# A change to a kernel

A Trainium2 kernel in Tile. Each change is traced through the code before it is run; then its result is given, and at the end why.

## The inputs

From the reference program:

~~~python
D_MODEL = 1024
BATCH = 1
SEQ = 2048
DEPTH = 1
N_MEM = 256
MIX_WIDTH = D_MODEL
CONV_WIDTH = MIX_WIDTH // 2
CONV_GROUPS = 8
CONV_K = 3
GLA_HEADS = 4
GLA_DV = (MIX_WIDTH - CONV_WIDTH) // GLA_HEADS
GLA_DK = GLA_DV // 2
GLA_K_TOTAL = GLA_HEADS * GLA_DK
GLA_V_TOTAL = GLA_HEADS * GLA_DV
GLA_LOWRANK = 16
GLA_GATE_NORM = 16.0
GLA_CHUNK = 64
XA_HEADS = 4
XA_HEAD_DIM = D_MODEL // XA_HEADS
D_FF = 4 * D_MODEL
EPS = 1e-6
SPLITS = [CONV_WIDTH, CONV_WIDTH, CONV_WIDTH,
          GLA_K_TOTAL, GLA_K_TOTAL, GLA_V_TOTAL, GLA_V_TOTAL,
          GLA_LOWRANK, GLA_LOWRANK]
W_IN_COLS = int(sum(SPLITS))
kernel_name = "hybrid_conv_gla_memxattn_encoder_block"
_drawn_inputs = setup_inputs
def setup_inputs(seed: int = 0) -> dict:
    key = jax.random.key(seed)
    ks = jax.random.split(key, 24)
    L, D = DEPTH, D_MODEL
    nrm = lambda k, shape, fan_in: jax.random.normal(k, shape, jnp.float32) * (fan_in ** -0.5)
    gain = lambda k, shape: 1.0 + 0.01 * jax.random.normal(k, shape, jnp.float32)
    bias = lambda k, shape: 0.1 * jax.random.normal(k, shape, jnp.float32)
    return {
        "x": jax.random.normal(ks[0], (BATCH, SEQ, D), jnp.float32),
        "mem": jax.random.normal(ks[1], (BATCH, N_MEM, D), jnp.float32),
        "mix_norm": gain(ks[2], (L, D)),
        "w_in": nrm(ks[3], (L, D, W_IN_COLS), D),
        "conv_w": nrm(ks[4], (L, CONV_K, CONV_WIDTH), CONV_K),
        "conv_norm": gain(ks[5], (L, CONV_WIDTH)),
        "w_af": nrm(ks[6], (L, GLA_LOWRANK, GLA_K_TOTAL), GLA_LOWRANK),
        "b_af": bias(ks[7], (L, GLA_K_TOTAL)),
        "w_ab": nrm(ks[8], (L, GLA_LOWRANK, GLA_K_TOTAL), GLA_LOWRANK),
        "b_ab": bias(ks[9], (L, GLA_K_TOTAL)),
        "gla_norm": gain(ks[10], (L, GLA_DV)),
        "w_out": nrm(ks[11], (L, MIX_WIDTH, D), MIX_WIDTH),
        "xa_norm": gain(ks[12], (L, D)),
        "mem_norm": gain(ks[13], (L, D)),
        "w_xq": nrm(ks[14], (L, D, D), D),
        "w_xkv": nrm(ks[15], (L, D, 2 * D), D),
        "w_xo": nrm(ks[16], (L, D, D), D),
        "mlp_norm": gain(ks[17], (L, D)),
        "w_up": nrm(ks[18], (L, D, D_FF), D),
        "w_down": nrm(ks[19], (L, D_FF, D), D_FF),
        "final_norm": gain(ks[20], (D,)),
    }
def setup_inputs(seed=0):
    import zlib
    import numpy as np
    out = dict(_drawn_inputs(seed))
    spreads = {}
    factors = {'mix_norm': 4.293,
     'conv_norm': 8.0,
     'b_af': 5.133,
     'b_ab': 4.993,
     'gla_norm': 8.0,
     'xa_norm': 8.0,
     'mem_norm': 8.0,
     'mlp_norm': 7.247,
     'final_norm': 5.925}
    for name, (base, spread) in spreads.items():
        noise = np.random.default_rng([zlib.crc32(name.encode()), seed]).standard_normal(out[name].shape)
        drawn = base * np.exp(spread * noise) if base else spread * noise
        out[name] = __import__('jax').numpy.asarray(drawn.astype(out[name].dtype))
    for name, factor in factors.items():
        out[name] = (out[name] * factor).astype(out[name].dtype)
    return out
~~~

## The kernel

This version passes the check below.

~~~python
from contextlib import ExitStack
import numpy as np
import concourse.bass as bass
import concourse.tile as tile
from concourse import mybir
from concourse._compat import with_exitstack
F32 = mybir.dt.float32
F32R = mybir.dt.float32r
I32 = mybir.dt.int32
AF = mybir.ActivationFunctionType
ALU = mybir.AluOpType
AX = mybir.AxisListType
EngineType = mybir.EngineType
P = 128
S = 2048
D = 1024
KT = D // P
TB = 512
EPS = 1e-6
NMEM = 256
XH = 4
H = 4
FF = 4096
@with_exitstack
def block_kernel(ctx, tc, x, mem, wm, wv, wlg, wlog, wout, wxk, wxv, wxqT, wxo, wup, wdn,
                 vecs, ones, consts, out):
    nc = tc.nc
    cpool = ctx.enter_context(tc.tile_pool(name="cpool", bufs=1))
    big = ctx.enter_context(tc.tile_pool(name="big", bufs=1))
    psp = ctx.enter_context(tc.tile_pool(name="psp", bufs=8, space=bass.MemoryType.PSUM))
    dram = ctx.enter_context(tc.tile_pool(name="dram", bufs=1, space=bass.MemoryType.DRAM))
    NA, NG = 25, 8
    def A4(dt=F32, shape=(P, 1024)):
        return big.tile(list(shape), dt, tag="a", name="a4", bufs=NA)
    def G4(dt=F32, shape=(P, 1024)):
        return big.tile(list(shape), dt, tag="g", name="g4", bufs=NG)
    def ST(dt=F32, shape=(P, 2048)):
        return big.tile(list(shape), dt, tag="st", name="st", bufs=2)
    def RAW(shape=(P, 1024)):
        return big.tile(list(shape), F32, tag="raw", name="raw", bufs=3)
    def CV():
        return big.tile([P, 1028], F32, tag="cv", name="cv", bufs=3)
    def T2(dt=F32, shape=(P, 512)):
        return big.tile(list(shape), dt, tag="t2", name="t2", bufs=7)
    def GT(dt=F32, shape=(P, 512)):
        return big.tile(list(shape), dt, tag="gt", name="gt", bufs=8)
    def SM(n, dt=F32):
        return big.tile([P, 16], dt, tag="sm", name="sm", bufs=11)[:, :n]
    def GS(n, dt=F32):
        return big.tile([P, 16], dt, tag="gs", name="gs", bufs=9)[:, :n]
    def PS(shape=(P, 512)):
        return psp.tile(list(shape), F32, tag="ps", name="ps", bufs=4)
    def PG(shape=(P, 512)):
        return psp.tile(list(shape), F32, tag="pg", name="pg", bufs=4)
    cst = cpool.tile([P, 514], F32, name="cst")
    ident = cst[:, 0:128]
    maskf = cst[:, 128:256].bitcast(I32).unsqueeze(1).broadcast_to([P, 4, P])
    reset = cst[:, 256:512]
    sgn = cst[:, 512:513]
    nsgn = cst[:, 513:514]
    vec = cpool.tile([P, 59], F32, name="vec")
    nc.sync.dma_start(vec, vecs)
    g_mix, g_xa, g_mem, g_mlp = (vec[:, 8 * i:8 * i + 8] for i in range(4))
    g_conv, g_gla, cw, one16 = vec[:, 32:36], vec[:, 36:37], vec[:, 37:49], vec[:, 49:50]
    g_fin, onec = vec[:, 50:58], vec[:, 58:59]
    oneb = cpool.tile([P, 128], F32R, name="oneb")
    one = T2()[:, :P]
    nc.sync.dma_start(one, ones)
    nc.vector.tensor_copy(oneb, one)
    nhalf = cpool.tile([P, 16], F32, name="nhalf")
    nc.vector.memset(nhalf, -0.5)
    zq = [dram.tile([P, S], F32, name=f"zq{i}") for i in range(2)]
    zk = [dram.tile([P, S], F32, name=f"zk{i}") for i in range(2)]
    zv = dram.tile([S, 512], F32, name="zv")
    zg = dram.tile([S, 512], F32, name="zg")
    zy = [dram.tile([P, S], F32, name=f"zy{i}") for i in range(8)]
    zA = dram.tile([D, 1024], F32, name="zA")
    zO = dram.tile([1024, D], F32, name="zO")
    x1d = dram.tile([D, S], F32, name="x1d")
    x2d = dram.tile([D, S], F32, name="x2d")
    def in_order(first, then):
        tc.add_manual_dep(then.ins, first.ins.name,
                          mybir.DependencyInfo(mybir.DependencyClass.NoSync, mybir.DependencyReason.DATA),
                          reason="one table set at a time")
    def split(src, hi, lo):
        mark["act"] = nc.scalar.copy(hi, src)
        nc.vector.tensor_tensor(out=lo, in0=src, in1=hi.bitcast(F32), op=ALU.subtract)
    mark = {}
    def behind(*keys):
        st = ExitStack()
        for k in keys:
            st.enter_context(tc.issue_after(mark[k].ins))
        return st
    def load_w(ap, shape=(P, 1024), T=A4):
        r = RAW(shape)
        mark["dma"] = nc.sync.dma_start(r, ap)
        hi, lo = T(F32R, shape), T(F32R, shape)
        split(r, hi, lo)
        return hi, lo
    def load_st(ap, shape=(P, D)):
        r = RAW(shape)
        nc.sync.dma_start(r, ap)
        w = ST(F32R, (P, 2) + tuple(shape[1:]))
        split(r, w[:, 0], w[:, 1])
        return w[:, 0], w[:, 1]
    def mm3(ps, L, R, first, last):
        (lh, ll), (rh, rl) = L, R
        nc.tensor.matmul(ps, lh, rh, start=first, stop=False)
        nc.tensor.matmul(ps, lh, rl, start=False, stop=False)
        mark["pe"] = nc.tensor.matmul(ps, ll, rh, start=False, stop=last)
    def rstd_of(ss, n, cnt, SM=SM, eng=nc.gpsimd):
        v = SM(n)
        eng.tensor_scalar(out=v, in0=ss, scalar1=1.0 / cnt, scalar2=EPS, op0=ALU.mult, op1=ALU.add)
        r = SM(n)
        nc.gpsimd.tensor_tensor(out=r, in0=v, in1=nhalf[:, :n], op=ALU.pow)
        return r
    def rstd_col(sq, PT):
        m = sq.shape[-1] // P
        ps = PT()
        for i in range(m):
            nc.tensor.matmul(ps[:, i:i + 1], sq[:, i * P:(i + 1) * P], onec, start=True, stop=True)
        return rstd_of(ps[:, :m], m, D, eng=nc.vector)
    def to_rows(rc, PT):
        m = rc.shape[-1]
        r = PT()[:, :m * P]
        for i in range(m):
            nc.tensor.matmul(r[:, i * P:(i + 1) * P], rc[:, i:i + 1].broadcast_to([P, P]), ident,
                             start=True, stop=True)
        return r
    def load_T(src, b, kp, xs):
        for j in range(2):
            kt = 2 * kp + j
            nc.sync.dma_start(xs[:, j], src[kt * P:(kt + 1) * P, b * TB:(b + 1) * TB])
        return xs
    def fold(tiles, SQ, eng):
        acc = None
        for t in tiles:
            sq = SQ()
            nc.scalar.activation(sq, t, AF.Square)
            if acc is None:
                acc = sq
            else:
                eng.tensor_tensor(out=acc, in0=acc, in1=sq, op=ALU.add)
        eng.tensor_tensor(out=acc[:, 0], in0=acc[:, 0], in1=acc[:, 1], op=ALU.add)
        return acc[:, 0]
    A2 = lambda dt=F32: A4(dt, (P, 2, TB))
    def blk_op(blk, kt, c0=0, n=TB):
        hi, lo = blk[kt // 2]
        return hi[:, kt % 2, c0:c0 + n], lo[:, kt % 2, c0:c0 + n]
    def prep_load(src, b, XS):
        return [load_T(src, b, kp, XS(kp)) for kp in range(4)]
    def prep_step(res, gain, r, kp, xt):
        hi, lo = A2(F32R), A2(F32R)
        for j in range(2):
            kt = 2 * kp + j
            nc.vector.scalar_tensor_tensor(out=xt[:, j], in0=xt[:, j], scalar=gain[:, kt:kt + 1], in1=r,
                                           op0=ALU.mult, op1=ALU.mult)
        split(xt, hi, lo)
        res.append((hi, lo))
    save = cpool.tile([P, 4, 8], F32, name="save")
    lr = []
    carry = cpool.tile([64, 8], F32, name="carry")
    def mtiles(tiles, blks, ws=None):
        ws = ws or [load_w(wm[idx]) for idx, _ in tiles]
        for bi, blk in enumerate(blks):
            for w, (_, evac) in zip(ws, tiles):
                ps = PS()
                for kt in range(KT):
                    sl = slice(kt * P, (kt + 1) * P)
                    mm3(ps, (w[0][:, sl], w[1][:, sl]), blk_op(blk, kt), kt == 0, kt == KT - 1)
                evac(bi, ps)
    def qk(hf, blks, ws):
        t0 = hf * 1024
        for pr in range(2):
            for z, idx, sc in ((zk, 2 + pr, 1.0), (zq, pr, 0.125)):
                def ev(bi, ps, z=z, sc=sc):
                    t = T2()
                    nc.scalar.mul(t, ps, sc)
                    nc.sync.dma_start(z[pr][:, t0 + bi * TB:t0 + (bi + 1) * TB], t)
                mtiles([(idx, ev)], blks, ws)
                ws = None
    def token_major(w, blks, t, n):
        ps = PS()[:, :n]
        for kt in range(KT):
            j, k = kt // w[0], kt % w[0]
            mm3(ps, blk_op(blks[t // 4], kt, (t % 4) * P, P), (w[1][j][0][:, k], w[1][j][1][:, k]),
                kt == 0, kt == KT - 1)
        return ps
    def vg_store(hf, t, ps, z, c, func):
        st = T2()[:, :256]
        if func is AF.Copy:
            nc.vector.tensor_copy(st, ps)
        else:
            nc.scalar.activation(st, ps, func)
        tok = hf * 1024 + t * P
        nc.sync.dma_start(z[tok:tok + P, c * 256:(c + 1) * 256], st)
    def vg(hf, blks, cs, meanwhile=None):
        def load(i):
            z, c = cs[i]
            f = load_st if i % 2 else load_w
            return 4, [f(wv[0 if z is zv else 1, c, j], (P, 4, 256)) for j in range(2)]
        w, nxt = None, load(0)
        for i, (z, c) in enumerate(cs):
            w, nxt = nxt, load(i + 1) if i + 1 < len(cs) else None
            for t in range(8):
                ps = token_major(w, blks, t, 256)
                vg_store(hf, t, ps, z, c, AF.Copy if z is zv else AF.Silu)
                if meanwhile:
                    next(meanwhile, None)
    def lr_g(hf, blks):
        lr.append((A4(F32R, (64, 1024)), A4(F32R, (64, 1024))))
        first = [w[32:64, 0:1] for w in lr[hf]]
        if hf == 0:
            for w in first:
                nc.vector.memset(w.bitcast(F32), 0.0)
        else:
            nc.scalar.copy(first[0], carry[32:64, 0:1])
            nc.vector.tensor_tensor(out=first[1], in0=carry[32:64, 0:1], in1=first[0].bitcast(F32), op=ALU.subtract)
        w = 3, [load_w(wlg[:, 3 * j:min(3 * j + 3, KT)], (P, min(3, KT - 3 * j), 288), T=G4) for j in range(3)]
        for b in range(2):
            lt = T2(F32, (P, 4, 64))
            nc.vector.memset(lt, 0.0)
            for t in range(4):
                ps = token_major(w, blks, 4 * b + t, 288)
                vg_store(hf, 4 * b + t, ps[:, 32:288], zg, 0, AF.Silu)
                nc.vector.tensor_copy(lt[:, t].rearrange("p (a b) -> p a b", a=2)[:, :, 0:16],
                                      ps[:, 0:32].rearrange("p (a b) -> p a b", a=2))
            ps = PG()
            for t in range(4):
                nc.tensor.transpose(ps[:64, t * P:(t + 1) * P], lt[:, t], ident)
            c0 = b * TB
            n = TB if b == 0 else TB - 1
            for r0, c1, n in ((0, c0, TB), (32, c0 + 1, n)):
                h_, l_ = (a[r0:r0 + 32, c1:c1 + n] for a in lr[hf])
                nc.scalar.activation(h_, ps[r0:r0 + 32, :n], AF.Identity, bias=one16[r0:r0 + 32])
                nc.vector.scalar_tensor_tensor(out=l_, in0=ps[r0:r0 + 32, :n], scalar=one16[r0:r0 + 32],
                                               in1=h_.bitcast(F32), op0=ALU.add, op1=ALU.subtract)
            if hf == 0 and b == 1:
                nc.vector.tensor_copy(carry[32:64, 0:1], ps[32:64, TB - 1:TB])
    def conv(hf, blks, cs, ws=None, meanwhile=None):
        n0 = 1022 if hf == 0 else 1026
        off = 1 if hf == 0 else 3
        a0 = 0 if hf == 0 else 1022
        def group(c, ws):
            HP, T = CV(), CV()
            if hf == 0:
                nc.vector.memset(HP[:, 0:1], 0.0)
            else:
                nc.vector.tensor_copy(HP[:, 0:3], save[:, c, 0:3])
                nc.vector.memset(HP[:, 1027:1028], 0.0)
            def ev_c(bi, ps):
                nc.scalar.copy(HP[:, off + bi * TB:off + (bi + 1) * TB], ps)
            def ev_u(bi, ps):
                sl = HP[:, off + bi * TB:off + (bi + 1) * TB]
                nc.vector.tensor_tensor(out=sl, in0=ps, in1=sl, op=ALU.mult)
                if bi == 1:
                    taps()
            def taps():
                nc.vector.tensor_scalar_mul(T[:, :n0], HP[:, 0:n0], cw[:, 3 * c:3 * c + 1])
                for tap in (1, 2):
                    nc.vector.scalar_tensor_tensor(out=T[:, :n0], in0=HP[:, tap:tap + n0],
                                                   scalar=cw[:, 3 * c + tap:3 * c + tap + 1],
                                                   in1=T[:, :n0], op0=ALU.mult, op1=ALU.add)
                if hf == 0:
                    nc.vector.tensor_copy(save[:, c, 0:3], HP[:, 1022:1025])
                else:
                    nc.vector.tensor_tensor(out=T[:, 0:2], in0=T[:, 0:2], in1=save[:, c, 4:6], op=ALU.mult)
            held = []
            def ev_b(bi, ps):
                if hf == 0 and c == 3 and bi == 0:
                    held.append(ps)
                    return
                for bj, pb in enumerate(held + [ps], start=bi - len(held)):
                    if hf == 0:
                        n = TB if bj == 0 else TB - 2
                        sl = T[:, bj * TB:bj * TB + n]
                        if bj == 1:
                            nc.vector.tensor_copy(save[:, c, 4:6], pb[:, TB - 2:TB])
                    else:
                        n = TB
                        sl = T[:, 2 + bj * TB:2 + (bj + 1) * TB]
                    nc.vector.tensor_tensor(out=sl, in0=pb[:, :n], in1=sl, op=ALU.mult)
            tiles = [(4 + 3 * c, ev_c), (5 + 3 * c, ev_u), (6 + 3 * c, ev_b)]
            if hf == 0 and c == 3:
                mtiles(tiles, blks)
            else:
                for t in tiles:
                    mtiles([t], blks, ws)
                    ws = None
                    if meanwhile and c == cs[-1]:
                        next(meanwhile, None)
            return T
        for c in cs:
            T = group(c, ws if c == cs[0] else None)
            nc.sync.dma_start(zy[c][:, a0:a0 + n0], T[:, :n0])
    def gla_decay(h, res):
        pr, r0 = h // 2, (h % 2) * 64
        hs = slice(h * P, (h + 1) * P)
        Q, K = [G4(), G4()], [G4(), G4()]
        pm, pe, de = GS(16), GS(16), GS(16)
        res.append((Q, K, de))
        for hf in range(2):
            for bi in range(2):
                ps = PG()
                sl = slice(bi * TB, (bi + 1) * TB)
                mm3(ps, (wlh[:, hs], wll[:, hs]), (lr[hf][0][:, sl], lr[hf][1][:, sl]), True, True)
                nc.scalar.activation(K[hf][:, sl], ps, AF.Abs)
                nc.vector.tensor_scalar_min(Q[hf][:, sl], ps, 0.0)
                yield
        exps = [nc.scalar.activation(K[hf], K[hf], AF.Exp, scale=-1.0) for hf in range(2)]
        yield
        lns = [nc.scalar.activation(K[hf], K[hf], AF.Ln, bias=1.0) for hf in range(2)]
        in_order(exps[1], lns[0])
        yield
        def sums(hf):
            nc.vector.tensor_tensor(out=K[hf], in0=Q[hf], in1=K[hf], op=ALU.subtract)
            for i in range(4):
                sl = slice(i * 256, (i + 1) * 256)
                nc.vector.tensor_tensor_scan(out=Q[hf][:, sl], data0=reset, data1=K[hf][:, sl], initial=0.0,
                                             op0=ALU.mult, op1=ALU.add)
            pv = Q[hf].rearrange("p (c t) -> p c t", t=P)
            m8 = pm[:, 8 * hf:8 * hf + 8].unsqueeze(2)
            nc.vector.tensor_copy(m8, pv[:, :, 63:64])
            nc.vector.tensor_copy(pe[:, 8 * hf:8 * hf + 8].unsqueeze(2), pv[:, :, 127:128])
            nc.vector.tensor_tensor(out=pv[:, :, 0:64], in0=pv[:, :, 0:64], in1=m8.broadcast_to([P, 8, 64]),
                                    op=ALU.subtract)
        def apply(hf):
            e = nc.scalar.activation(K[hf], Q[hf], AF.Exp, scale=nsgn)
            if hf == 0:
                in_order(lns[1], e)
            nc.scalar.activation(Q[hf], Q[hf], AF.Exp, scale=sgn)
            for T, z in ((K[hf], zk), (Q[hf], zq)):
                for bi in range(2):
                    r = GT()
                    c0 = hf * 1024 + bi * TB
                    for o in (0, 64):
                        nc.sync.dma_start(r[o:o + 64], z[pr][r0:r0 + 64, c0:c0 + TB])
                    sl = slice(bi * TB, (bi + 1) * TB)
                    nc.gpsimd.tensor_tensor(out=T[:, sl], in0=T[:, sl], in1=r, op=ALU.mult)
        sums(0)
        yield
        apply(0)
        sums(1)
        yield
        apply(1)
        yield
        nc.vector.memset(de, 0.0)
        nc.vector.tensor_tensor(out=de[0:64, 1:16], in0=pe[0:64, 0:15], in1=pm[0:64, 1:16], op=ALU.add)
        nc.vector.tensor_tensor(out=de[64:128, 0:15], in0=pe[64:128, 0:15], in1=pm[64:128, 1:16], op=ALU.add)
        nc.scalar.activation(de, de, AF.Exp, scale=1.0 / 16.0)
        yield
    def load_v(h, j):
        v = GT(F32, (P, 4, P))
        nc.sync.dma_start(v, zv[j * TB:(j + 1) * TB, h * P:(h + 1) * P].rearrange("(c p) d -> p c d", p=P))
        return v
    def chunk(c):
        return c // 8, slice((c % 8) * P, (c % 8 + 1) * P)
    def gla_states(h, Q, K, de):
        St = ST(F32, (P, 16, P))
        nc.vector.memset(St[0:64, 0], 0.0)
        nc.vector.memset(St[64:128, 15], 0.0)
        kts = [None] * 4
        def keys(j):
            pk = PG((P, 4, P))
            for c in range(4):
                hf, sl = chunk(4 * j + c)
                nc.tensor.transpose(pk[:, c], K[hf][:, sl], ident)
            kts[j] = GT(F32, (P, 4, P))
            nc.scalar.copy(kts[j], pk)
        def upd(j):
            v = load_v(h, j)
            pu = PG((P, 4, P))
            for c in range(4):
                nc.tensor.matmul(pu[:, c], kts[j][:, c], v[:, c], start=True, stop=True)
            c0 = 4 * j
            for r, lo, hi, sh in ((slice(0, 64), c0, min(c0 + 4, 15), 1), (slice(64, 128), max(c0, 1), c0 + 4, -1)):
                eb = de[r, lo + sh:hi + sh].unsqueeze(2).broadcast_to([64, hi - lo, P])
                nc.vector.tensor_tensor(out=St[r, lo + sh:hi + sh], in0=pu[r, lo - c0:hi - c0], in1=eb, op=ALU.mult)
        def scan():
            for i in range(2, 16):
                for r, a, b in ((slice(0, 64), i, i - 1), (slice(64, 128), 15 - i, 16 - i)):
                    nc.vector.scalar_tensor_tensor(out=St[r, a], in0=St[r, b], scalar=de[r, a:a + 1], in1=St[r, a],
                                                   op0=ALU.mult, op1=ALU.add)
        return St, keys, upd, scan
    def gla_out(h, Q, K, St):
        ats, ys = [None] * 4, [None] * 4
        def attn(j):
            pf, pb = PG((P, 4, P)), PG((P, 4, P))
            for c in range(4):
                hf, sl = chunk(4 * j + c)
                nc.tensor.matmul(pf[:, c], K[hf][0:64, sl], Q[hf][0:64, sl], start=True, stop=True)
                nc.tensor.matmul(pb[:, c], K[hf][64:128, sl], Q[hf][64:128, sl], start=True, stop=True)
            at = ats[j] = GT(F32, (P, 4, P))
            nc.scalar.copy(at, pb)
            nc.vector.copy_predicated(at, maskf, pf)
        def outp(j):
            v = load_v(h, j)
            po = PG((P, 4, P))
            for c in range(4):
                hf, sl = chunk(4 * j + c)
                nc.tensor.matmul(po[:, c], Q[hf][:, sl], St[:, 4 * j + c], start=True, stop=False)
                nc.tensor.matmul(po[:, c], ats[j][:, c], v[:, c], start=False, stop=True)
            sg = GT(F32, (P, 4, P))
            nc.sync.dma_start(sg, zg[j * TB:(j + 1) * TB, h * P:(h + 1) * P].rearrange("(c p) d -> p c d", p=P))
            y = ys[j] = GT(F32, (P, 4, P))
            nc.scalar.activation(y, po, AF.Square)
            ss = GS(4)
            nc.vector.tensor_reduce(out=ss, in_=y, op=ALU.add, axis=AX.X)
            r = rstd_of(ss, 4, P, GS)
            nc.vector.tensor_tensor(out=y, in0=po, in1=r.unsqueeze(2).broadcast_to([P, 4, P]), op=ALU.mult)
            nc.gpsimd.tensor_tensor(out=y, in0=y, in1=sg, op=ALU.mult)
        def fin(j):
            pt = PG((P, 4, P))
            for c in range(4):
                nc.tensor.transpose(pt[:, c], ys[j][:, c], ident)
            yt = GT(F32, (P, 4, P))
            nc.scalar.mul(yt, pt, g_gla)
            nc.sync.dma_start(zy[4 + h][:, j * TB:(j + 1) * TB], yt.rearrange("p c t -> p (c t)"))
        return attn, outp, fin
    rmem = cpool.tile([P, NMEM], F32, name="rmem")
    memT = []
    def mem_part(q):
        mt = G4(F32, (P, 4, NMEM))
        nc.sync.dma_start(mt, mem[q * TB:(q + 1) * TB, :].rearrange("(k p) t -> p k t", p=P))
        for j in range(2):
            hi, lo = GT(F32R, (P, 2, NMEM)), GT(F32R, (P, 2, NMEM))
            for i in range(2):
                kt = 4 * q + 2 * j + i
                if q == 0:
                    nc.scalar.activation(hi[:, i], mt[:, 2 * j + i], AF.Copy, scale=g_mem[:, kt:kt + 1])
                else:
                    nc.vector.tensor_scalar_mul(hi[:, i], mt[:, 2 * j + i], g_mem[:, kt:kt + 1])
                nc.vector.scalar_tensor_tensor(out=lo[:, i], in0=mt[:, 2 * j + i], scalar=g_mem[:, kt:kt + 1],
                                               in1=hi[:, i].bitcast(F32), op0=ALU.mult, op1=ALU.subtract)
            memT.append((hi, lo))
        return mt
    def kv_mm(wsrc, h, T, ws=None):
        ps = PS((P, 2, NMEM))
        for j in range(2):
            w = load_w(wsrc[2 * h + j], T=T) if ws is None else ws[j]
            for kt in range(KT):
                sl = slice(kt * P, (kt + 1) * P)
                mh, ml = memT[kt // 2]
                mm3(ps[:, j], (w[0][:, sl], w[1][:, sl]), (mh[:, kt % 2], ml[:, kt % 2]),
                    kt == 0, kt == KT - 1)
        return ps
    def kv_out(ps):
        hi, lo, v = T2(F32R, (P, 2, NMEM)), T2(F32R, (P, 2, NMEM)), T2(F32, (P, 2, NMEM))
        nc.vector.tensor_tensor(out=v, in0=ps, in1=rmem.unsqueeze(1).broadcast_to([P, 2, NMEM]), op=ALU.mult)
        split(v, hi, lo)
        return hi, lo
    def xa_key(h, K, T):
        kh, kl = K
        w = [load_w(wxqT[2 * h + j], T=T) for j in range(2)]
        for dt in range(KT):
            sl = slice(dt * P, (dt + 1) * P)
            ps = PS()
            for j in range(2):
                mm3(ps[:, :NMEM], (w[j][0][:, sl], w[j][1][:, sl]), (kh[:, j], kl[:, j]), j == 0, j == 1)
            st = T2()
            nc.scalar.activation(st[:, :NMEM], ps[:, :NMEM], AF.Copy, scale=g_xa[:, dt:dt + 1])
            nc.sync.dma_start(zA[sl, h * NMEM:(h + 1) * NMEM], st[:, :NMEM])
    def xa_value(h, V, T):
        vh, vl = V
        w = [load_w(wxo[2 * h + j], T=T) for j in range(2)]
        for m in range(2):
            for n in range(2):
                ns = slice(n * TB, (n + 1) * TB)
                ps = PS()
                for j in range(2):
                    mm3(ps, (vh[:, j, m * P:(m + 1) * P], vl[:, j, m * P:(m + 1) * P]),
                        (w[j][0][:, ns], w[j][1][:, ns]), j == 0, j == 1)
                st = T2()
                nc.scalar.copy(st, ps)
                row = h * NMEM + m * P
                nc.sync.dma_start(zO[row:row + P, ns], st)
    def y_tiles(b, kp):
        if b == 2 and kp < 2:
            w = ST(F32R, (P, 2, 2, TB))
            return [(w[:, 0, j], w[:, 1, j]) for j in range(2)]
        if b == 2:
            return [(GT(F32R), GT(F32R)) for j in range(2)]
        T = A4 if b == 1 else G4
        hi, lo = T(F32R, (P, 2, TB)), T(F32R, (P, 2, TB))
        return [(hi[:, j], lo[:, j]) for j in range(2)]
    def rsqrt(vs, rs):
        lns = [nc.scalar.activation(r, v, AF.Ln) for v, r in zip(vs, rs)]
        for j, (v, r) in enumerate(zip(vs, rs)):
            e = nc.scalar.activation(r, r, AF.Exp, scale=-0.5)
            if j == 0:
                in_order(lns[-1], e)
        for v, r in zip(vs, rs):
            t = T2()[:, :r.shape[-1]]
            nc.scalar.activation(t, r, AF.Square)
            nc.vector.tensor_tensor(out=t, in0=t, in1=v, op=ALU.mult)
            nc.vector.tensor_scalar(out=t, in0=t, scalar1=-0.5, scalar2=1.5, op0=ALU.mult, op1=ALU.add)
            nc.vector.tensor_tensor(out=r, in0=t, in1=r, op=ALU.mult)
    def y_load(b, kp):
        y = RAW((P, 2, TB))
        for j in range(2):
            nc.sync.dma_start(y[:, j], zy[2 * kp + j][:, b * TB:(b + 1) * TB])
        sqs = []
        if kp < 2:
            for j in range(2):
                sq, sh, sl = T2(), T2(F32R), T2(F32R)
                nc.scalar.activation(sq, y[:, j], AF.Square)
                split(sq, sh, sl)
                sqs.append((sq, sh, sl))
        return y, sqs
    def y_split(b, kp, y, sqs):
        PT = PS if b == 0 else PG
        vs = []
        for sq, sh, sl in sqs:
            ps = PT()
            nc.tensor.matmul(ps, oneb, sh, start=True, stop=False)
            nc.tensor.matmul(ps, oneb, sl, start=False, stop=True)
            nc.vector.tensor_scalar(out=ps, in0=ps, scalar1=1.0 / 64, scalar2=EPS, op0=ALU.mult, op1=ALU.add)
            vs.append(ps)
        rs = [sq for sq, _, _ in sqs]
        if rs:
            rsqrt(vs, rs)
        for j, r in enumerate(rs):
            c = 2 * kp + j
            nc.vector.scalar_tensor_tensor(out=y[:, j], in0=y[:, j], scalar=g_conv[:, c:c + 1], in1=r,
                                           op0=ALU.mult, op1=ALU.mult)
        res = y_tiles(b, kp)
        for j in range(2):
            split(y[:, j], *res[j])
        return res
    SB = 256
    NS = S // SB
    live = {}
    def xa_in(s, h=None):
        xs = []
        h = [(G4(F32R, (P, 4, SB)), G4(F32R, (P, 4, SB))) for q in range(2)] if h is None else h
        for q in range(2):
            xt = RAW((P, 4, SB)) if q == 0 else CV()[:, :D].rearrange("p (k t) -> p k t", k=4)
            nc.sync.dma_start(xt, x1d[q * TB:(q + 1) * TB, s * SB:(s + 1) * SB].rearrange("(k p) t -> p k t", p=P))
            n = len(h) // 2
            for i in range(n):
                split(xt[:, i * 4 // n:(i + 1) * 4 // n], *h[q * n + i])
            xs.append(xt)
        f = T2(F32, (P, 2, SB))
        sq = A4(F32, (P, 4, SB))
        nc.scalar.activation(sq, xs[0], AF.Square)
        nc.vector.tensor_tensor(out=f, in0=sq[:, 0:2], in1=sq[:, 2:4], op=ALU.add)
        nc.scalar.activation(sq, xs[1], AF.Square)
        nc.vector.tensor_tensor(out=sq[:, 0:2], in0=sq[:, 0:2], in1=sq[:, 2:4], op=ALU.add)
        nc.vector.tensor_tensor(out=f, in0=f, in1=sq[:, 0:2], op=ALU.add)
        nc.vector.tensor_tensor(out=f[:, 0], in0=f[:, 0], in1=f[:, 1], op=ALU.add)
        n = 8 // len(h)
        live[s] = dict(xs=xs, f=f[:, 0], pr=[],
                       h=[(h[kt // n][0][:, kt % n], h[kt // n][1][:, kt % n]) for kt in range(KT)])
    def xa_rstd(s):
        L = live[s]
        r = rstd_col(L["f"], PG)
        L["sc"], L["nsc"] = SM(2), SM(2)
        nc.vector.tensor_scalar_mul(L["sc"], r, 1.0 / 16)
        nc.vector.tensor_scalar_mul(L["nsc"], r, -1.0 / 16)
    def xa_scores(s, i, n):
        L = live[s]
        ns = slice(n * TB, (n + 1) * TB)
        ts_ = slice(i * P, (i + 1) * P)
        ps = PS((P, 2, NMEM))
        pv = ps.rearrange("p a b -> p (a b)")
        for kt in range(KT):
            hh, hl = L["h"][kt]
            mm3(pv, (hh[:, ts_], hl[:, ts_]), (wA[kt][0][:, ns], wA[kt][1][:, ns]), kt == 0, kt == KT - 1)
        mx, sm, rs = SM(2), SM(2), SM(2)
        nc.vector.tensor_reduce(out=mx, in_=ps, op=ALU.max, axis=AX.X)
        nc.vector.tensor_scalar_mul(mx, mx, L["nsc"][:, i:i + 1])
        pr = T2(F32, (P, 2, NMEM))
        for j in range(2):
            nc.scalar.activation(pr[:, j], ps[:, j], AF.Exp, bias=mx[:, j:j + 1], scale=L["sc"][:, i:i + 1],
                                 accum_out=sm[:, j:j + 1])
        nc.vector.reciprocal(rs, sm)
        nc.vector.tensor_tensor(out=pr, in0=pr, in1=rs.unsqueeze(2).broadcast_to([P, 2, NMEM]), op=ALU.mult)
        L["pr"].append(pr.rearrange("p a b -> p (a b)"))
    def xa_probs(s, i):
        L = live[s]
        if i == 0:
            L["p"] = [(GT(F32R, (P, 2, SB)), GT(F32R, (P, 2, SB))) for _ in range(4)]
        ts_ = slice(i * P, (i + 1) * P)
        for n in range(2):
            src = L["pr"][2 * i + n]
            ps = PG((P, 4, P))
            for j in range(4):
                nc.tensor.transpose(ps[:, j], src[:, j * P:(j + 1) * P], ident)
            for a in range(2):
                hi, lo = (w[:, :, ts_] for w in L["p"][2 * n + a])
                split(ps[:, 2 * a:2 * a + 2], hi, lo)
    def xa_out(s, q):
        L = live[s]
        xt = L["xs"][q]
        for i in range(4):
            ds = slice((4 * q + i) * P, (4 * q + i + 1) * P)
            ps = PG()[:, :SB]
            for kt in range(KT):
                ph, pl = L["p"][kt // 2]
                mm3(ps, (wO[kt][0][:, ds], wO[kt][1][:, ds]), (ph[:, kt % 2], pl[:, kt % 2]), kt == 0, kt == KT - 1)
            nc.vector.tensor_tensor(out=xt[:, i], in0=ps, in1=xt[:, i], op=ALU.add)
        nc.sync.dma_start(x2d[q * TB:(q + 1) * TB, s * SB:(s + 1) * SB].rearrange("(k p) t -> p k t", p=P), xt)
    def xa_last(s):
        L = live[s]
        pss = [(PG if d % 2 == 0 else PS)()[:, :SB] for d in range(KT)]
        for kt in range(KT):
            ph, pl = L["p"][kt // 2]
            for d in range(KT):
                ds = slice(d * P, (d + 1) * P)
                mm3(pss[d], (wO[kt][0][:, ds], wO[kt][1][:, ds]), (ph[:, kt % 2], pl[:, kt % 2]),
                    kt == 0, kt == KT - 1)
        for q in range(2):
            xt = L["xs"][q]
            for i in range(4):
                nc.vector.tensor_tensor(out=xt[:, i], in0=pss[4 * q + i], in1=xt[:, i], op=ALU.add)
            nc.sync.dma_start(x2d[q * TB:(q + 1) * TB, s * SB:(s + 1) * SB].rearrange("(k p) t -> p k t", p=P), xt)
    XR = lambda i: RAW((P, 2, TB)) if i % 2 == 0 else CV()[:, :D].rearrange("p (j t) -> p j t", j=2)
    def block_sq(b, eng):
        xs = prep_load(x, b, lambda i: A2())
        return xs, fold(xs, A2, eng)
    def block_rows(rc, PT):
        r = T2()
        nc.scalar.copy(r, to_rows(rc, PT))
        return r
    def block_steps(xs, r):
        blk = []
        for kp in range(4):
            prep_step(blk, g_mix, r, kp, xs[kp])
        return blk
    with tc.manual_schedule(engines={EngineType.PE}):
        mts = [mem_part(0)]
        ws = [load_w(wxk[0])]
        mts.append(mem_part(1))
        ws.append(load_w(wxk[1]))
        nc.sync.dma_start(cst, consts)
        mps = kv_mm(wxk, 0, G4, ws)
        sq = fold([mt[:, 2 * j:2 * j + 2] for mt in mts for j in range(2)], lambda: T2(F32, (P, 2, NMEM)), nc.vector)
        nc.scalar.copy(rmem, to_rows(rstd_col(sq, PS), PS))
        K0 = kv_out(mps)
        K1 = kv_mm(wxk, 1, A4)
        xa_key(0, K0, G4)
        with behind("dma", "act"):
            xs0, sq0 = block_sq(0, nc.vector)
        K1 = kv_out(K1)
        K2 = kv_mm(wxk, 2, A4)
        ws = [load_w(wxk[6 + j], T=A4) for j in range(2)]
        rc0 = rstd_col(sq0, PG)
        xa_key(1, K1, G4)
        with behind("dma", "act"):
            xs1, sq1 = block_sq(1, nc.gpsimd)
        r0 = block_rows(rc0, PG)
        K2 = kv_out(K2)
        K3 = kv_mm(wxk, 3, A4, ws)
        xa_key(2, K2, G4)
        blks = [block_steps(xs0, r0)]
        rc1 = rstd_col(sq1, PG)
        K3 = kv_out(K3)
        r1 = block_rows(rc1, PG)
        xa_key(3, K3, G4)
        w0 = [load_w(wm[2])]
        blks.append(block_steps(xs1, r1))
    qk(0, blks, w0)
    lr_g(0, blks)
    vg(0, blks, ((zg, 1), (zv, 0), (zv, 1)))
    conv(0, blks, range(4))
    with tc.manual_schedule(engines={EngineType.PE}):
        V0 = kv_mm(wxv, 0, G4)
        V1 = kv_mm(wxv, 1, G4)
        V0 = kv_out(V0)
        xa_value(0, V0, G4)
        with behind("dma", "act"):
            xs0, sq0 = block_sq(2, nc.vector)
        V1 = kv_out(V1)
        V2 = kv_mm(wxv, 2, G4)
        rc0 = rstd_col(sq0, PG)
        xa_value(1, V1, G4)
        with behind("dma", "act"):
            xs1, sq1 = block_sq(3, nc.gpsimd)
        r0 = block_rows(rc0, PG)
        V2 = kv_out(V2)
        V3 = kv_mm(wxv, 3, G4)
        xa_value(2, V2, G4)
        blks = [block_steps(xs0, r0)]
        rc1 = rstd_col(sq1, PG)
        V3 = kv_out(V3)
        r1 = block_rows(rc1, PG)
        xa_value(3, V3, G4)
        w0 = [load_w(wm[2])]
        blks.append(block_steps(xs1, r1))
    qk(1, blks, w0)
    lr_g(1, blks)
    wl = T2(F32, (64, 512))
    nc.sync.dma_start(wl, wlog)
    wls = A4(F32R, (64, 2, 512))
    wlh, wll = wls[:, 0], wls[:, 1]
    split(wl, wlh, wll)
    dec = []
    def decays():
        gens = [gla_decay(h, dec) for h in (0, 1)]
        for g in gens:
            for _ in range(4):
                next(g)
                yield
        for g in gens:
            for _ in g:
                yield
    with tc.manual_schedule(engines={EngineType.PE, EngineType.Activation, EngineType.DVE}):
        meanwhile = decays()
        vg(1, blks, ((zg, 1), (zv, 0), (zv, 1)), meanwhile)
        for _ in meanwhile:
            pass
    St, keys, upd, scan = gla_states(0, *dec[0])
    w0 = [load_st(wm[4])]
    with behind("pe"):
        for j in range(5):
            if j < 4:
                keys(j)
            if j > 0:
                upd(j - 1)
    scan()
    for h in range(H):
        attn, outp, fin = gla_out(h, *dec[h][:2], St)
        if h + 1 < H:
            St, keys, upd, scan = gla_states(h + 1, *dec[h + 1])
        for j in range(6):
            if j < 4:
                attn(j)
                if h + 1 < H:
                    keys(j)
            if 0 < j < 5:
                outp(j - 1)
                if h + 1 < H:
                    upd(j - 1)
            if j > 1:
                fin(j - 2)
        if h + 1 < H:
            scan()
        if h + 2 < H:
            for _ in gla_decay(h + 2, dec):
                pass
    nxt, wo = [], []
    def first_y():
        for kp in (0, 1):
            wo.append(load_w(wout[kp]))
            nxt.append(y_split(0, kp, *y_load(0, kp)))
            yield
    conv(1, blks, range(4), w0, first_y())
    nxt += [y_split(0, kp, *y_load(0, kp)) for kp in (2, 3)]
    wo += [load_w(wout[kt]) for kt in range(2, KT)]
    for b in range(4):
        bs = slice(b * TB, (b + 1) * TB)
        yb, nxt = nxt, []
        if b == 3:
            xts, pss = [], []
            xa_in(0, [(A4(F32R, (P, 4, SB)), A4(F32R, (P, 4, SB))) for q in range(2)])
            for d in range(KT):
                xts.append(GT())
                nc.sync.dma_start(xts[d], x[d * P:(d + 1) * P, bs])
                pss.append((PS if d % 2 == 0 else PG)())
            for kt in range(KT):
                for d in range(KT):
                    ds = slice(d * P, (d + 1) * P)
                    mm3(pss[d], (wo[kt][0][:, ds], wo[kt][1][:, ds]), yb[kt // 2][kt % 2], kt == 0, kt == KT - 1)
            for d in range(KT):
                nc.vector.tensor_tensor(out=xts[d], in0=pss[d], in1=xts[d], op=ALU.add)
                nc.sync.dma_start(x1d[d * P:(d + 1) * P, bs], xts[d])
            continue
        for dp in range(KT // 2):
            ld = y_load(b + 1, dp)
            xt = load_T(x, b, dp, CV()[:, :D].rearrange("p (j t) -> p j t", j=2))
            for j in range(2):
                d = 2 * dp + j
                ds = slice(d * P, (d + 1) * P)
                ps = PS()
                for kt in range(KT):
                    mm3(ps, (wo[kt][0][:, ds], wo[kt][1][:, ds]), yb[kt // 2][kt % 2], kt == 0, kt == KT - 1)
                nc.vector.tensor_tensor(out=xt[:, j], in0=ps, in1=xt[:, j], op=ALU.add)
                nc.sync.dma_start(x1d[ds, bs], xt[:, j])
            nxt.append(y_split(b + 1, dp, *ld))
    row = lambda z, kt: z[kt * P:(kt + 1) * P, :]
    wA = [load_w(row(zA, kt)) if kt < 6 else load_st(row(zA, kt)) for kt in range(KT)]
    xa_rstd(0)
    for i in range(4):
        xa_scores(0, i // 2, i % 2)
        if i == 0:
            xa_in(1, [(GT(F32R, (P, 2, SB)), GT(F32R, (P, 2, SB))) for _ in range(4)])
            xa_rstd(1)
            wO = [load_w(row(zO, kt), T=A4 if kt < 6 else G4) for kt in range(KT)]
    for s in range(NS):
        if s + 1 < NS:
            xa_scores(s + 1, 0, 0)
            if s > 0:
                xa_probs(s, 0)
            xa_scores(s + 1, 0, 1)
            if s > 0:
                xa_probs(s, 1)
            xa_scores(s + 1, 1, 0)
            xa_scores(s + 1, 1, 1)
            if s == 0:
                xa_probs(s, 0)
                xa_probs(s, 1)
        else:
            xa_probs(s, 0)
            xa_probs(s, 1)
            for kp in range(4):
                prep_step(blks[0], g_mlp, rs[0], kp, load_T(x2d, 0, kp, XR(kp)))
            ws = [load_w(wup[f]) for f in range(2)]
            xa_last(s)
            for kp in range(4):
                prep_step(blks[1], g_mlp, rs[1], kp, load_T(x2d, 1, kp, XR(kp)))
            continue
        xa_out(s, 0)
        if s + 2 < NS:
            xa_in(s + 2)
        else:
            G2 = lambda: G4(F32, (P, 2, TB))
            rs, blks = [A4()[:, :TB], A4()[:, :TB]], [[], []]
            sq = [fold(prep_load(x2d, b, XR), G2, nc.gpsimd) for b in (0, 1)]
        xa_out(s, 1)
        if s + 2 < NS:
            xa_rstd(s + 2)
        else:
            for b in range(2):
                nc.scalar.copy(rs[b], to_rows(rstd_col(sq[b], PS), PS))
    def final_norm(acc, cs, n, hf, sq):
        PT = PG if hf == 0 else PS
        r = to_rows(rstd_col(sq, PT), PT)
        for d in range(KT):
            nc.vector.scalar_tensor_tensor(out=acc[d][:, cs], in0=acc[d][:, cs], scalar=g_fin[:, d:d + 1], in1=r,
                                           op0=ALU.mult, op1=ALU.mult)
            c0 = hf * 1024 + cs.start
            nc.sync.dma_start(out[d * P:(d + 1) * P, c0:c0 + n], acc[d][:, cs])
    G = 2
    NG_ = FF // P // G
    for hf in range(2):
        hs = slice(hf * 1024, (hf + 1) * 1024)
        acc = []
        for d in range(KT):
            if d < 4:
                if d % 2 == 0:
                    two = ST(F32, (P, 2, 1024))
                acc.append(two[:, d % 2])
            else:
                acc.append(G4())
            nc.sync.dma_start(acc[d], x2d[d * P:(d + 1) * P, hs])
        early = []
        for g in range(NG_):
            fs = range(G * g, G * g + G)
            if g > 0:
                ws = [load_w(wup[f]) for f in fs]
            if hf == 0 and g in (NG_ - 4, NG_ - 3):
                b = 2 + g - (NG_ - 4)
                r = CV()[:, :TB]
                early.append((r, fold([load_T(x2d, b, kp, RAW((P, 2, TB))) for kp in range(4)], A2, nc.gpsimd)))
            us = [[None] * G for _ in range(2)]
            last = g == NG_ - 1
            for bi in range(2):
                for j in range(G):
                    ps = PS()
                    for kt in range(KT):
                        ks = slice(kt * P, (kt + 1) * P)
                        mm3(ps, (ws[j][0][:, ks], ws[j][1][:, ks]), blk_op(blks[bi], kt), kt == 0, kt == KT - 1)
                    r = T2()
                    nc.scalar.activation(r, ps, AF.Relu)
                    u = T2()
                    nc.vector.scalar_tensor_tensor(out=u, in0=ps, scalar=0.0, in1=r, op0=ALU.max, op1=ALU.mult)
                    if j == 0:
                        ut = G4(F32R, (P, 2, TB))
                        uh, ul = ut[:, 0], ut[:, 1]
                    else:
                        uh, ul = GT(F32R), GT(F32R)
                    split(u, uh, ul)
                    us[bi][j] = (uh, ul)
                if last and hf == 0 and bi == 0:
                    nb = [[], []]
                    for kp in range(4):
                        prep_step(nb[0], g_mlp, early[0][0], kp, load_T(x2d, 2, kp, RAW((P, 2, TB))))
            wd = [load_w(wdn[f]) for f in fs]
            if last and hf == 0:
                ws = [load_w(wup[f]) for f in range(G)]
            if hf == 0 and g in (NG_ - 3, NG_ - 2):
                r, sq = early[g - (NG_ - 3)]
                nc.scalar.copy(r, to_rows(rstd_col(sq, PS), PS))
            cols = [(0, TB), (TB, TB)]
            if last and hf == 1:
                cols = [(0, TB), (TB, SB), (TB + SB, SB)]
            late = []
            for c0, n in cols:
                cs = slice(c0, c0 + n)
                sq = None
                for d in range(KT):
                    ds = slice(d * P, (d + 1) * P)
                    ps = PG()[:, :n]
                    for j in range(G):
                        uh, ul = us[c0 // TB][j]
                        o = c0 % TB
                        mm3(ps, (wd[j][0][:, ds], wd[j][1][:, ds]), (uh[:, o:o + n], ul[:, o:o + n]),
                            j == 0, j == G - 1)
                    nc.vector.tensor_tensor(out=acc[d][:, cs], in0=ps, in1=acc[d][:, cs], op=ALU.add)
                    if last and hf == 0 and (c0 // TB * 8 + d) % 4 == 3:
                        kp = (c0 // TB * 8 + d) // 4
                        prep_step(nb[1], g_mlp, early[1][0], kp, load_T(x2d, 3, kp, RAW((P, 2, TB))))
                    if last:
                        q = GT()[:, :n]
                        nc.scalar.activation(q, acc[d][:, cs], AF.Square)
                        if sq is None:
                            sq = q
                        else:
                            nc.gpsimd.tensor_tensor(out=sq, in0=sq, in1=q, op=ALU.add)
                for f in late:
                    f()
                if last:
                    late = [lambda a=(acc, cs, n, hf, sq): final_norm(*a)]
            for f in late:
                f()
            if last and hf == 0:
                blks = nb
def kernel(x, mem, mix_norm, w_in, conv_w, conv_norm, w_af, b_af, w_ab, b_ab, gla_norm, w_out,
           xa_norm, mem_norm, w_xq, w_xkv, w_xo, mlp_norm, w_up, w_down, final_norm):
    import concourse.bacc as bacc
    from concourse.bass_utils import run_bass_kernel_spmd
    f = np.float32
    def mtiles(w):
        n = w.shape[1] // P
        return np.ascontiguousarray(np.asarray(w).reshape(KT, P, n, P).transpose(2, 1, 0, 3)).reshape(n, P, D)
    w_in = np.asarray(w_in)[0]
    cb, cc, cu = w_in[:, 0:512], w_in[:, 512:1024], w_in[:, 1024:1536]
    cols = [w_in[:, 1536:2048]]
    for c in range(4):
        sl = slice(c * P, (c + 1) * P)
        cols += [cc[:, sl], cu[:, sl], cb[:, sl]]
    wm = mtiles(np.concatenate(cols, axis=1))
    wv = w_in[:, 2048:3072].reshape(2, 4, P, 4, 256).transpose(3, 0, 2, 1, 4).reshape(2, 2, 2, P, 4, 256)
    wlg = np.concatenate([w_in[:, 3072:3104], w_in[:, 2560:2816]], axis=1).reshape(KT, P, 288).transpose(1, 0, 2)
    wlog = np.zeros((64, H, 2, 64), f)
    wlog[0:16, :, 0] = np.asarray(w_af)[0].reshape(16, H, 64)
    wlog[32:48, :, 1] = np.asarray(w_ab)[0].reshape(16, H, 64)
    wlog[16, :, 0] = np.asarray(b_af)[0].reshape(H, 64)
    wlog[16, :, 1] = np.asarray(b_ab)[0].reshape(H, 64)
    w_xkv = np.asarray(w_xkv)[0]
    vec = lambda a: np.asarray(a).reshape(-1, P).T
    vecs = np.concatenate([vec(mix_norm), vec(xa_norm), vec(mem_norm), vec(mlp_norm), vec(conv_norm),
                           vec(gla_norm), np.asarray(conv_w)[0].reshape(3, 4, P).transpose(2, 1, 0).reshape(P, 12),
                           (np.arange(P) == 16).astype(f)[:, None], vec(final_norm), np.ones((P, 1), f)], axis=1)
    i = np.arange(P)
    ones = ((i[:, None] // 64) == (i[None, :] // 64)).astype(f)
    consts = np.zeros((P, 514), f)
    consts[:, 0:128] = np.eye(P)
    consts[:, 128:256] = i[:, None] <= i[None, :]
    consts[:, 256:512] = (np.arange(256) % 64) != 0
    consts[:64, 512], consts[64:, 512] = 1 / 16, -1 / 16
    consts[:64, 513], consts[64:, 513] = -1 / 16, 1 / 16
    given = {
        "x": np.asarray(x)[0].T, "mem": np.asarray(mem)[0].T, "wm": wm, "wv": wv, "wlg": wlg,
        "wlog": wlog.reshape(64, 512), "wout": np.asarray(w_out)[0].reshape(KT, P, D),
        "wxk": mtiles(w_xkv[:, :D]), "wxv": mtiles(w_xkv[:, D:]),
        "wxqT": np.asarray(w_xq)[0].T.reshape(KT, P, D), "wxo": np.asarray(w_xo)[0].reshape(KT, P, D),
        "wup": mtiles(np.asarray(w_up)[0]), "wdn": np.asarray(w_down)[0].reshape(FF // P, P, D),
        "vecs": vecs, "ones": ones, "consts": consts,
    }
    nc = bacc.Bacc("TRN2", target_bir_lowering=False, num_devices=1)
    arrays, args = {}, []
    for name, a in given.items():
        a = np.ascontiguousarray(a)
        arrays[f"in_{name}"] = a
        args.append(nc.dram_tensor(f"in_{name}", a.shape, mybir.dt.from_np(a.dtype), kind="ExternalInput").ap())
    res = nc.dram_tensor("out_y", (D, S), F32, kind="ExternalOutput").ap()
    with tile.TileContext(nc) as tc:
        block_kernel(tc, *args, res)
    r = run_bass_kernel_spmd(nc, [arrays], core_ids=[0])
    return np.ascontiguousarray(r.results[0]["out_y"].reshape(D, S).T)[None]
~~~

## The check

Each version is built for the chip and then run in the instruction-level simulator with its race detector on. The run must end, and the outputs must be finite and agree with the reference within bounds. A version can fail by a data race, a semaphore race, a deadlock, NaN or inf, wrong values, a read of memory that it has not written, or a refusal by the build. The simulator fills memory that was never written with NaN and refuses most reads of bytes that still belong to an earlier tile. Tile gives a tile its slot at its first write; tiles of one tag take their slots in the order in which the code first writes them, while other ready work may be reordered; a deadlock over slots is found when the kernel is built.

## Change 1, to the kernel above

~~~diff
--- before.py
+++ after.py
@@ -194,14 +194,14 @@
             nc.scalar.activation(st, ps, func)
         tok = hf * 1024 + t * P
         nc.sync.dma_start(z[tok:tok + P, c * 256:(c + 1) * 256], st)
-    def vg(hf, blks, cs, meanwhile=None):
-        def load(i):
-            z, c = cs[i]
-            f = load_st if i % 2 else load_w
-            return 4, [f(wv[0 if z is zv else 1, c, j], (P, 4, 256)) for j in range(2)]
-        w, nxt = None, load(0)
-        for i, (z, c) in enumerate(cs):
-            w, nxt = nxt, load(i + 1) if i + 1 < len(cs) else None
+    VG = ((zg, 1), (zv, 0), (zv, 1))
+    def vg_load(i):
+        z, c = VG[i]
+        f = load_st if i % 2 else load_w
+        return 4, [f(wv[0 if z is zv else 1, c, j], (P, 4, 256)) for j in range(2)]
+    def vg(hf, blks, nxt, meanwhile=None):
+        for i, (z, c) in enumerate(VG):
+            w, nxt = nxt, vg_load(i + 1) if i + 1 < len(VG) else None
             for t in range(8):
                 ps = token_major(w, blks, t, 256)
                 vg_store(hf, t, ps, z, c, AF.Copy if z is zv else AF.Silu)
@@ -217,6 +217,7 @@
             nc.scalar.copy(first[0], carry[32:64, 0:1])
             nc.vector.tensor_tensor(out=first[1], in0=carry[32:64, 0:1], in1=first[0].bitcast(F32), op=ALU.subtract)
         w = 3, [load_w(wlg[:, 3 * j:min(3 * j + 3, KT)], (P, min(3, KT - 3 * j), 288), T=G4) for j in range(3)]
+        nxt = vg_load(0)
         for b in range(2):
             lt = T2(F32, (P, 4, 64))
             nc.vector.memset(lt, 0.0)
@@ -237,6 +238,7 @@
                                                in1=h_.bitcast(F32), op0=ALU.add, op1=ALU.subtract)
             if hf == 0 and b == 1:
                 nc.vector.tensor_copy(carry[32:64, 0:1], ps[32:64, TB - 1:TB])
+        return nxt
     def conv(hf, blks, cs, ws=None, meanwhile=None):
         n0 = 1022 if hf == 0 else 1026
         off = 1 if hf == 0 else 3
@@ -407,8 +409,9 @@
             ss = GS(4)
             nc.vector.tensor_reduce(out=ss, in_=y, op=ALU.add, axis=AX.X)
             r = rstd_of(ss, 4, P, GS)
-            nc.vector.tensor_tensor(out=y, in0=po, in1=r.unsqueeze(2).broadcast_to([P, 4, P]), op=ALU.mult)
-            nc.gpsimd.tensor_tensor(out=y, in0=y, in1=sg, op=ALU.mult)
+            for c in range(4):
+                nc.vector.scalar_tensor_tensor(out=y[:, c], in0=po[:, c], scalar=r[:, c:c + 1], in1=sg[:, c],
+                                               op0=ALU.mult, op1=ALU.mult)
         def fin(j):
             pt = PG((P, 4, P))
             for c in range(4):
@@ -660,8 +663,7 @@
         w0 = [load_w(wm[2])]
         blks.append(block_steps(xs1, r1))
     qk(0, blks, w0)
-    lr_g(0, blks)
-    vg(0, blks, ((zg, 1), (zv, 0), (zv, 1)))
+    vg(0, blks, lr_g(0, blks))
     conv(0, blks, range(4))
     with tc.manual_schedule(engines={EngineType.PE}):
         V0 = kv_mm(wxv, 0, G4)
@@ -688,7 +690,7 @@
         w0 = [load_w(wm[2])]
         blks.append(block_steps(xs1, r1))
     qk(1, blks, w0)
-    lr_g(1, blks)
+    w1 = lr_g(1, blks)
     wl = T2(F32, (64, 512))
     nc.sync.dma_start(wl, wlog)
     wls = A4(F32R, (64, 2, 512))
@@ -706,7 +708,7 @@
                 yield
     with tc.manual_schedule(engines={EngineType.PE, EngineType.Activation, EngineType.DVE}):
         meanwhile = decays()
-        vg(1, blks, ((zg, 1), (zv, 0), (zv, 1)), meanwhile)
+        vg(1, blks, w1, meanwhile)
         for _ in meanwhile:
             pass
     St, keys, upd, scan = gla_states(0, *dec[0])
@@ -743,10 +745,12 @@
         for kp in (0, 1):
             wo.append(load_w(wout[kp]))
             nxt.append(y_split(0, kp, *y_load(0, kp)))
+            if kp == 1:
+                wo.extend(load_st(wout[kt]) for kt in (2, 3))
             yield
     conv(1, blks, range(4), w0, first_y())
     nxt += [y_split(0, kp, *y_load(0, kp)) for kp in (2, 3)]
-    wo += [load_w(wout[kt]) for kt in range(2, KT)]
+    wo += [load_w(wout[kt]) for kt in range(4, KT)]
     for b in range(4):
         bs = slice(b * TB, (b + 1) * TB)
         yb, nxt = nxt, []
~~~

### Trace

1. Hunks in order.
- `vg`: `load` becomes `vg_load` over the fixed tuple `VG`; the first load arrives as `nxt`. Tags `raw`, `a`, `st`.
- `lr_g`: calls `vg_load(0)` after its own three weight loads (tag `g`) and returns it. Four `a` tiles are written earlier.
- `gla_out.outp`: a broadcast multiply plus a gpsimd multiply become four `scalar_tensor_tensor` on `y[:, c]`, `po[:, c]`, `r[:, c:c+1]`, `sg[:, c]`.
- Call sites: `vg(0, blks, lr_g(0, blks))`, `w1 = lr_g(1, blks)`, `vg(1, blks, w1, meanwhile)`.
- `first_y`: at kp == 1, `wo` is extended by `load_st(wout[kt])` for kt 2, 3. Two `st` tiles, where four `a` tiles stood.
- The later list starts at kt 4.

2. Does `vg` load the same data under the same names? `VG = ((zg, 1), (zv, 0), (zv, 1))` equals the tuple formerly passed, and `zg`, `zv` are created above it. Trip i=0: w is the passed load, nxt is `vg_load(1)` through `load_st`. Trip i=1: w is the `st` pair, nxt is `vg_load(2)` through `load_w`. Trip i=2: nxt is None. `w, nxt = nxt, vg_load(...)` evaluates the right side first, so the old `nxt` becomes w. Matching.

3. Does the earlier load overfill tag `a` (25 slots)? At hf=1: `blks` holds 2 × 4 × 2 = 16; `lr[0]` and `lr[1]` hold 4; `vg_load(0)` holds 2 × 2 = 4; `wls` holds 1. Total 25, the same live set as before in another order (`wls` now after the four). Nothing before `wls` waits on it: `token_major` in `lr_g` uses `w` in tag `g`, three pairs, six of eight slots. At hf=0 the sum is 16 + 2 + 4 = 22. `vg_load(2)` takes four again after trip 0's matmuls release theirs. Its count fits without slack.

4. Does moving the load out of the manual-schedule block at hf=1 strand an order? The splits of `vg_load(0)` on scalar and vector now precede the block in code and need only DMA data from `wv` and `raw` slots. The block then starts with `vg_load(1)`, as its trip 0 did. No wait there points forward.

5. Are the new vector operands legal in `outp`? Output `y[:, c]` is SBUF [128, 128] fp32; in0 is PSUM, in1 `sg[:, c]` SBUF, scalar r a [128, 1] SBUF column. Only one tensor input lies in PSUM, which the Trainium skill's PSUM page allows for VectorE. `y` held the squares; `tensor_reduce` into `ss` reads them, and `r` depends on `ss`, so the overwrite follows. `sg` is loaded by DMA before use. Value: (po · r) · sg, as before. `fin` reads `ys[j]` afterwards; Tile tracks that dependency. Sound.

6. Are the contents of `wo` in order? After kp=0 and kp=1 `wo` has indices 0 and 1; the extend adds 2 and 3 before the `yield`; afterwards 4 to 7 are added. `first_y` is resumed three times by `conv` at c == 3 (`meanwhile and c == cs[-1]`), so both kp trips run. `load_st` with shape (P, D) makes a tile (P, 2, 1024) and returns `w[:, 0]`, `w[:, 1]`, each [128, 1024]; `wo[kt][0][:, ds]` indexes it properly. Indices agree.

7. Are the `st` slots (bufs=2) free when the two new tiles are written, and for how long are they held? Code order of `st` tiles in this region: St0, `w0` (wm[4]), St1, St2, St3, then wo[2], wo[3]. `w0` is last read in `conv`'s first tile of c=0, and St3 in `gla_out(3)`; neither depends on `wo`. So the two can be obtained. Their readers are every `mm3(ps, (wo[kt][0][:, ds], ...` of b = 0, 1, 2 and the `mm3(pss[d], ...` of b = 3. A tile is released only after all its accessors, so both `st` slots stay taken until the kt = 2 and kt = 3 matmuls of b = 3.

8. Which `st` tile comes next? In the b loop, b=0 runs `y_split(1, dp)`, and `y_tiles(1, ..)` takes A4. At b=1 `y_split(2, dp)` calls `y_tiles(2, dp)`, whose first branch is `if b == 2 and kp < 2: w = ST(F32R, (P, 2, 2, TB))`. So dp=0 and dp=1 each ask for an `st` slot, written first by `split(y[:, j], *res[j])`. Both slots hold wo[2] and wo[3]. The old code held `wo[2:]` in tag `a`, so the two slots were free there.

9. Could b = 3's matmuls run early and free the slots? Their moving data `yb` for b = 3 comes from `y_split(3, dp)` in tag `g`, which does not itself read b = 2's result. But the matmuls write `pss[d]`, with d even from `PS`. Tag `ps` has four buffers, first written in code order, and b = 2's eight `ps = PS()` tiles stand before these. The first write to b = 2's d=0 tile is the kt=0 matmul, reading `yb[0][0]`, which is y(2) of kp=0, the tile waiting for an `st` slot. So:
- y(2) kp=0 waits for wo[2] or wo[3] to be released;
- that release waits for the b = 3 matmuls of all d at kt = 2 or 3, the even d in `ps`;
- those first writes wait behind b = 2's `ps` tiles;
- b = 2's first matmul waits for y(2) kp=0.
The circle closes.

10. A second link confirms it. With y(2) of kp=0 unwritten, y(2)'s `raw` tile `y` stays unreleased as well, and later `y_load` tiles of that tag queue behind it. For kp=2, 3 of b=2, eight `GT` tiles are asked for; b = 3's `xts` are eight further `GT` tiles. Those links only tighten the circle; step 9 needs none of them.

11. Is any escape present, such as odd d alone? Release needs all accessors of a tile, even d included. Nothing in the diff alters `y_tiles` or the `st` count of 2.

12. Weighing: the reordered `vg` load, the fused vector operation and the call sites hold. The `st` circle depends on slot counts, tag order and data dependencies alone, so it occurs on every schedule, and slot deadlocks are found while the kernel is built, before any value is computed. The forecast is a deadlock over tag `st` between wo[2]/wo[3] and the y tiles of block 2.

Verdict before the run: it deadlocks (chance of passing: 3 in 100).

### Result

The version deadlocked.

~~~text
DeadlockException: Deadlock detected!
Tile gt_8118 (needed by I-8119, InstDMACopy from kernel.py::762) is waiting for a slot of tag 'gt' (without tag= or offset=, a tile's tag is its name) of pool 'big' (bufs=8); all of that tag's slots are held by gt_7686, gt_7687, gt_7688, gt_7689, gt_7754, gt_7755, gt_7756, gt_7757.
Tile st_7520 (needed by I-7521, InstTensorCopy from kernel.py::86) is waiting for a slot of tag 'st' (without tag= or offset=, a tile's tag is its name) of pool 'big' (bufs=2); all of that tag's slots are held by st_6979, st_6984.
Tile cv_8035 (needed by I-8036, InstDMACopy from kernel.py::133) is waiting for a slot of tag 'cv' (without tag= or offset=, a tile's tag is its name) of pool 'big' (bufs=3); all of that tag's slots are held by cv_7777, cv_7879, cv_7969.
Tile raw_8350 (needed by I-8351, InstDMACopy from kernel.py::96) is waiting for a slot of tag 'raw' (without tag= or offset=, a tile's tag is its name) of pool 'big' (bufs=3); all of that tag's slots are held by raw_7424, raw_7525, raw_8102.
If the tiles on a line above must be live at the same time, raise bufs= for their tag or give some of them another tag.
  line 972, in kernel: with tile.TileContext(nc) as tc:
~~~

## Trying a fix

Step 9 found it. `st_7520` is a half of block 2's y; `st_6979` and `st_6984` are `wo[2]` and `wo[3]`, filling bufs=2. The two weights left tag `a` four slots emptier, so that y belongs there; `load_w` instead would starve `conv`'s last weights: 16+8+2 exceeds 25.

~~~diff
--- before.py
+++ after.py
@@ -479,10 +479,7 @@
                 nc.sync.dma_start(zO[row:row + P, ns], st)
     def y_tiles(b, kp):
-        if b == 2 and kp < 2:
-            w = ST(F32R, (P, 2, 2, TB))
-            return [(w[:, 0, j], w[:, 1, j]) for j in range(2)]
-        if b == 2:
+        if b == 2 and kp > 1:
             return [(GT(F32R), GT(F32R)) for j in range(2)]
-        T = A4 if b == 1 else G4
+        T = A4 if b in (1, 2) else G4
         hi, lo = T(F32R, (P, 2, TB)), T(F32R, (P, 2, TB))
         return [(hi[:, j], lo[:, j]) for j in range(2)]
~~~

Block 2's y no longer asks for `st`. Tag `a` then holds 12 weight tiles, 8 of block 1 and 4 of block 2: 24 of 25. The five tiles of `xa_in(0)` wait only for block 1's matmuls, and `wA` for block 3's, which depend on neither. Tile shapes stay within their slots. A second fault hidden behind the deadlock, in the fused `outp` or the early load, remains possible but unlikely. Chance of passing: 90 in 100.

The patched version passed the check.

The run confirms that the patched version builds and passes; it was not run on a chip. The patch cures the fault for the check: the change stays whole, and block 2's y takes the four `a` slots that `wo[2]` and `wo[3]` left. "a half of block 2's y" is false: one `st` tile holds `hi` and `lo` for two of its eight 128-row tiles, a quarter. "The five tiles of `xa_in(0)` wait only for block 1's matmuls" holds for slots of tag `a` alone: the second `hi` and `lo` pair is split from a `CV()` tile, which queues behind block 2's four `cv` tiles and so also waits for block 2's matmuls; those do not depend on it. No run tested the fused `outp` or the early load alone.

## Why change 1 failed

A tile keeps one of its tag's `bufs=` slots until its last access, which is how Tile works. A weight read by every output block therefore keeps its slot until block 3's matmuls, and each tile of that tag first written after the weight that a block's matmuls wait for, those of `y_tiles` included, must find a slot among the others. Before the change `wo[2]` and `wo[3]` lived in tag `a`, and `st` was free for block 2.

On a chip. The build stops while the instructions are being ordered, so no program exists and nothing reaches a chip.

The trace in hindsight. The forecast was right, and step 9 decided it. The run bears out steps 7 and 8, including that the two weight tiles obtain their slots.

Step 10 is false in "later `y_load` tiles of that tag queue behind it". Tag `raw` has three slots and y(2) kp=0 and 1 likely hold two, raw_7424 and raw_7525. The third kept turning: gt_7686 to gt_7689 and gt_7754 to gt_7757, likely y(2) kp=2 and 3, were written from later `raw` tiles. The tile reported waiting is raw_8350, whose DMA is likely a `load_w`. Step 10's `gt` count, eight against eight, is borne out, but "Those links only tighten the circle" is false for it: no matmul of b = 3 reads `xts`, so that wait adds no link to the circle.

Step 4's "need only DMA data from `wv` and `raw` slots" leaves out the four `a` slots that those splits write, which step 3 counts; nothing turned on it.

To carry over. When a weight that lives across a block loop is moved to another tag, list every tile of that tag first written after the weight and before the weight's last reader, including ones behind a branch such as `b == 2 and kp < 2`, and check that each one that the weight's readers depend on, through data or through the order of tiles in a tag, can have a slot while the weight keeps its own.
